# Hybrid attention/SSM layer: reordered prologue loads and transposes, retuned stream shares, longer deferral of output transposes, reordered chunk state update, interleaved tail loads

A Trainium2 kernel in Tile, reviewed for correctness before it was run.

## The reference

~~~python
import math
import jax, jax.numpy as jnp
from jax import lax
import numpy as np
D_MODEL = 1024
BATCH = 1
SEQ = 1024
DEPTH = 1
ATT_HEADS = 8
ATT_QK_DIM = 64
ATT_V_DIM = 2 * ATT_QK_DIM
ATT_QK_WIDTH = ATT_HEADS * 2 * ATT_QK_DIM
ATT_WIDTH = ATT_HEADS * ATT_V_DIM
Q_BLOCK = 128
REL_BUCKETS = 32
REL_MAX_DIST = 128
SSM_INNER = 2 * D_MODEL
SSM_HEAD_DIM = 64
SSM_HEADS = SSM_INNER // SSM_HEAD_DIM
SSM_GROUPS = 8
SSM_HEADS_PER_GROUP = SSM_HEADS // SSM_GROUPS
SSM_STATE = 128
SSM_CONV = 4
SSM_CHUNK = 256
SSM_CONV_DIM = SSM_INNER + 2 * SSM_GROUPS * SSM_STATE
N_BRANCH = 2
EPS = 1e-6
SPLITS = (ATT_QK_WIDTH, ATT_QK_WIDTH, ATT_WIDTH, ATT_WIDTH,
          SSM_INNER, SSM_CONV_DIM, SSM_HEADS, N_BRANCH * D_MODEL)
D_IN_PROJ = sum(SPLITS)
SPLIT_IDX = [int(v) for v in np.cumsum(SPLITS)[:-1]]
kernel_name = "hybrid_diffattn_mamba2_gated_parallel"
def lambda_init_fn(layer_idx):
    return 0.8 - 0.6 * math.exp(-0.3 * layer_idx)
def rmsnorm(x, g):
    xf = x.astype(jnp.float32)
    y = xf * lax.rsqrt(jnp.mean(xf * xf, axis=-1, keepdims=True) + EPS)
    return (y * g.astype(jnp.float32)).astype(x.dtype)
def group_rmsnorm(y, g, groups):
    shape = y.shape
    yg = y.reshape(*shape[:-1], groups, shape[-1] // groups).astype(jnp.float32)
    yg = yg * lax.rsqrt(jnp.mean(yg * yg, axis=-1, keepdims=True) + EPS)
    return (yg.reshape(shape) * g.astype(jnp.float32)).astype(y.dtype)
def t5_bucket(n):
    max_exact = REL_BUCKETS // 2
    nf = jnp.maximum(n, 1).astype(jnp.float32)
    large = max_exact + (jnp.log(nf / max_exact) / math.log(REL_MAX_DIST / max_exact)
                         * (REL_BUCKETS - max_exact)).astype(jnp.int32)
    large = jnp.minimum(large, REL_BUCKETS - 1)
    return jnp.where(n < max_exact, n, large)
def diff_attention(q, k, v, rel_bias, lam):
    b, s, h = q.shape[0], q.shape[1], q.shape[2]
    nblk = s // Q_BLOCK
    qb = q.reshape(b, nblk, Q_BLOCK, h, 2, ATT_QK_DIM).swapaxes(0, 1)
    k_pos = jnp.arange(s)
    scale = ATT_QK_DIM ** -0.5
    def block(args):
        i, q_i = args
        q_pos = i * Q_BLOCK + jnp.arange(Q_BLOCK)
        dist = q_pos[:, None] - k_pos[None, :]
        causal = dist >= 0
        bias = rel_bias[t5_bucket(jnp.maximum(dist, 0))]
        bias = jnp.transpose(bias, (2, 0, 1)).astype(jnp.float32)
        logits = jnp.einsum('bqhcd,bkhcd->bhcqk', q_i, k).astype(jnp.float32) * scale
        logits = logits + bias[None, :, None]
        logits = jnp.where(causal, logits, -jnp.inf)
        p = jax.nn.softmax(logits, axis=-1)
        a = p[:, :, 0] - lam * p[:, :, 1]
        return jnp.einsum('bhqk,bkhe->bqhe', a.astype(v.dtype), v)
    out = lax.map(block, (jnp.arange(nblk), qb))
    return out.swapaxes(0, 1).reshape(b, s, h, ATT_V_DIM)
def causal_depthwise_conv(u, w, bias):
    y = lax.conv_general_dilated(u, w[:, None, :].astype(u.dtype), window_strides=(1,),
                                 padding=[(SSM_CONV - 1, 0)],
                                 dimension_numbers=('NWC', 'WIO', 'NWC'),
                                 feature_group_count=u.shape[-1])
    return y + bias
def ssd_chunked_scan(xs, dt, A, Bm, Cm):
    b, s = xs.shape[0], xs.shape[1]
    pad = (-s) % SSM_CHUNK
    sp = s + pad
    nc = sp // SSM_CHUNK
    G, HG, P, N, L = SSM_GROUPS, SSM_HEADS_PER_GROUP, SSM_HEAD_DIM, SSM_STATE, SSM_CHUNK
    X = xs * dt[..., None]
    Adt = dt.astype(jnp.float32) * A.astype(jnp.float32)
    X = jnp.pad(X, ((0, 0), (0, pad), (0, 0), (0, 0)))
    Adt = jnp.pad(Adt, ((0, 0), (0, pad), (0, 0)))
    Bp = jnp.pad(Bm, ((0, 0), (0, pad), (0, 0), (0, 0)))
    Cp = jnp.pad(Cm, ((0, 0), (0, pad), (0, 0), (0, 0)))
    Xc = X.reshape(b, nc, L, G, HG, P).swapaxes(0, 1)
    Ac = Adt.reshape(b, nc, L, SSM_HEADS).swapaxes(0, 1)
    Bc = Bp.reshape(b, nc, L, G, N).swapaxes(0, 1)
    Cc = Cp.reshape(b, nc, L, G, N).swapaxes(0, 1)
    idx = jnp.arange(L)
    tril = idx[:, None] >= idx[None, :]
    def step(state, inp):
        Xk, Ak, Bk, Ck = inp
        a_cs = jnp.cumsum(Ak, axis=1)
        a_cs = a_cs.transpose(0, 2, 1).reshape(b, G, HG, L)
        seg = a_cs[..., :, None] - a_cs[..., None, :]
        Lmat = jnp.exp(jnp.where(tril, seg, -jnp.inf))
        cb = jnp.einsum('blgn,bsgn->bgls', Ck, Bk)
        y_diag = jnp.einsum('bgls,bghls,bsghp->blghp', cb, Lmat, Xk)
        y_off = jnp.einsum('blgn,bghpn,bghl->blghp', Ck, state, jnp.exp(a_cs))
        decay_to_end = jnp.exp(a_cs[..., -1:] - a_cs)
        new_state = state * jnp.exp(a_cs[..., -1])[..., None, None] + \
            jnp.einsum('bsgn,bghs,bsghp->bghpn', Bk, decay_to_end, Xk)
        return new_state, (y_diag + y_off).astype(jnp.float32)
    state0 = jnp.zeros((b, G, HG, P, N), jnp.float32)
    _, y = lax.scan(step, state0, (Xc, Ac, Bc, Cc))
    y = y.swapaxes(0, 1).reshape(b, sp, SSM_HEADS, P)
    return y[:, :s]
def setup_inputs(seed: int = 0) -> dict:
    key = jax.random.key(seed)
    ks = jax.random.split(key, 20)
    f32 = jnp.float32
    x = jax.random.normal(ks[0], (BATCH, SEQ, D_MODEL), f32)
    g_pre = 1.0 + 0.05 * jax.random.normal(ks[1], (DEPTH, D_MODEL), f32)
    w_in = jax.random.normal(ks[2], (DEPTH, D_MODEL, D_IN_PROJ), f32) * D_MODEL ** -0.5
    att_lambda_q1 = 0.1 * jax.random.normal(ks[3], (DEPTH, ATT_QK_DIM), f32)
    att_lambda_k1 = 0.1 * jax.random.normal(ks[4], (DEPTH, ATT_QK_DIM), f32)
    att_lambda_q2 = 0.1 * jax.random.normal(ks[5], (DEPTH, ATT_QK_DIM), f32)
    att_lambda_k2 = 0.1 * jax.random.normal(ks[6], (DEPTH, ATT_QK_DIM), f32)
    att_subln_g = 1.0 + 0.05 * jax.random.normal(ks[7], (DEPTH, ATT_V_DIM), f32)
    rel_bias = 0.5 * jax.random.normal(ks[8], (REL_BUCKETS, ATT_HEADS), f32)
    conv_w = jax.random.normal(ks[9], (DEPTH, SSM_CONV, SSM_CONV_DIM), f32) * SSM_CONV ** -0.5
    conv_b = 0.02 * jax.random.normal(ks[10], (DEPTH, SSM_CONV_DIM), f32)
    u = jax.random.uniform(ks[11], (DEPTH, SSM_HEADS), f32)
    dt0 = jnp.exp(u * (math.log(0.1) - math.log(0.001)) + math.log(0.001))
    dt_bias = dt0 + jnp.log(-jnp.expm1(-dt0))
    a_log = jnp.log(jax.random.uniform(ks[12], (DEPTH, SSM_HEADS), f32, 1.0, 16.0))
    d_skip = 1.0 + 0.1 * jax.random.normal(ks[13], (DEPTH, SSM_HEADS), f32)
    ssm_norm_g = 1.0 + 0.05 * jax.random.normal(ks[14], (DEPTH, SSM_INNER), f32)
    w_att_proj = jax.random.normal(ks[15], (DEPTH, ATT_WIDTH, D_MODEL), f32) * ATT_WIDTH ** -0.5
    w_ssm_proj = jax.random.normal(ks[16], (DEPTH, SSM_INNER, D_MODEL), f32) * SSM_INNER ** -0.5
    w_out = jax.random.normal(ks[17], (DEPTH, D_MODEL, D_MODEL), f32) * D_MODEL ** -0.5
    g_post = 1.0 + 0.05 * jax.random.normal(ks[18], (DEPTH, D_MODEL), f32)
    return {"x": x, "g_pre": g_pre, "w_in": w_in,
            "att_lambda_q1": att_lambda_q1, "att_lambda_k1": att_lambda_k1,
            "att_lambda_q2": att_lambda_q2, "att_lambda_k2": att_lambda_k2,
            "att_subln_g": att_subln_g, "rel_bias": rel_bias,
            "conv_w": conv_w, "conv_b": conv_b, "dt_bias": dt_bias, "a_log": a_log,
            "d_skip": d_skip, "ssm_norm_g": ssm_norm_g,
            "w_att_proj": w_att_proj, "w_ssm_proj": w_ssm_proj, "w_out": w_out,
            "g_post": g_post}
def reference(x, g_pre, w_in, att_lambda_q1, att_lambda_k1, att_lambda_q2, att_lambda_k2,
              att_subln_g, rel_bias, conv_w, conv_b, dt_bias, a_log, d_skip, ssm_norm_g,
              w_att_proj, w_ssm_proj, w_out, g_post):
    b, s, _ = x.shape
    for layer in range(DEPTH):
        lambda_init = lambda_init_fn(layer)
        h = rmsnorm(x, g_pre[layer])
        proj = h @ w_in[layer]
        q, k, v, g_att, z, xbc, dt_raw, merge_logits = jnp.split(proj, SPLIT_IDX, axis=-1)
        q = q.reshape(b, s, ATT_HEADS, 2, ATT_QK_DIM)
        k = k.reshape(b, s, ATT_HEADS, 2, ATT_QK_DIM)
        v = v.reshape(b, s, ATT_HEADS, ATT_V_DIM)
        lam = (jnp.exp(jnp.sum(att_lambda_q1[layer].astype(jnp.float32) * att_lambda_k1[layer].astype(jnp.float32)))
               - jnp.exp(jnp.sum(att_lambda_q2[layer].astype(jnp.float32) * att_lambda_k2[layer].astype(jnp.float32)))
               + lambda_init)
        o = diff_attention(q, k, v, rel_bias, lam)
        o = rmsnorm(o, att_subln_g[layer]) * (1.0 - lambda_init)
        o = o.reshape(b, s, ATT_WIDTH) * jax.nn.silu(g_att)
        y_att = o @ w_att_proj[layer]
        xbc = jax.nn.silu(causal_depthwise_conv(xbc, conv_w[layer], conv_b[layer]))
        xs, Bm, Cm = jnp.split(xbc, [SSM_INNER, SSM_INNER + SSM_GROUPS * SSM_STATE], axis=-1)
        xs = xs.reshape(b, s, SSM_HEADS, SSM_HEAD_DIM)
        Bm = Bm.reshape(b, s, SSM_GROUPS, SSM_STATE)
        Cm = Cm.reshape(b, s, SSM_GROUPS, SSM_STATE)
        dt = jax.nn.softplus((dt_raw + dt_bias[layer]).astype(jnp.float32))
        A = -jnp.exp(a_log[layer].astype(jnp.float32))
        y = ssd_chunked_scan(xs, dt.astype(xs.dtype), A, Bm, Cm)
        y = y + xs.astype(jnp.float32) * d_skip[layer].astype(jnp.float32)[:, None]
        y = y.reshape(b, s, SSM_INNER).astype(x.dtype) * jax.nn.silu(z)
        y = group_rmsnorm(y, ssm_norm_g[layer], SSM_GROUPS)
        y_ssm = y @ w_ssm_proj[layer]
        gate_att, gate_ssm = jnp.split(merge_logits, 2, axis=-1)
        mixed = jax.nn.sigmoid(gate_att) * y_att + jax.nn.sigmoid(gate_ssm) * y_ssm
        out = mixed @ w_out[layer]
        x = x + rmsnorm(out, g_post[layer])
    return x
_drawn_inputs = setup_inputs
def setup_inputs(seed=0):
    import zlib
    import numpy as np
    out = dict(_drawn_inputs(seed))
    spreads = {}
    factors = {'att_lambda_q1': 6.755,
     'att_lambda_k1': 4.907,
     'att_lambda_q2': 8.0,
     'att_subln_g': 3.522,
     'conv_b': 3.161}
    for name, (base, spread) in spreads.items():
        noise = np.random.default_rng([zlib.crc32(name.encode()), seed]).standard_normal(out[name].shape)
        drawn = base * np.exp(spread * noise) if base else spread * noise
        out[name] = __import__('jax').numpy.asarray(drawn.astype(out[name].dtype))
    for name, factor in factors.items():
        out[name] = (out[name] * factor).astype(out[name].dtype)
    return out
~~~

## The kernel before

This version passed the check below.

Parts that the change does not touch are left out, as marked.

~~~python
import math
from contextlib import ExitStack
import numpy as np
import concourse.bass as bass
import concourse.tile as tile
from concourse import mybir
from concourse._compat import with_exitstack
F32 = mybir.dt.float32
F32R = mybir.dt.float32r
I32 = mybir.dt.int32
AF = mybir.ActivationFunctionType
ALU = mybir.AluOpType
AX = mybir.AxisListType
P = 128
D = 1024
S = 1024
NT = S // P
KT = D // P
HEADS = 8
DK = 64
DV = 128
NBUCKET = 32
MAX_DIST = 128
INNER = 2048
SH = 32
SG = 8
HG = 4
PH = 64
NS = 128
CONV = 4
EPS = 1e-6
LAMBDA_INIT = 0.8 - 0.6 * math.exp(-0.3 * 0)
OQ, OK, OV, OG = 0, 1024, 2048, 3072
OZ = 4096
OX = OZ + INNER
OB = OX + INNER
OC = OB + SG * NS
ODT = OC + SG * NS
OM = ODT + SH
NEAR = 384
AHEAD = 2000
CI, CU, CM, CE = 0, 128, 256, 384
NCONST = CE + NEAR
# ... lines 44 to 63 left out
def tile_hybrid_layer(ctx: ExitStack, tc: tile.TileContext, x, g_pre, w_in, lq1, lk1, lq2, lk2,
# ... lines 65 to 70 left out
    const = ctx.enter_context(tc.tile_pool(name="const", bufs=1))
    dram = ctx.enter_context(tc.tile_pool(name="dram", bufs=1, space=bass.MemoryType.DRAM))
    small = ctx.enter_context(tc.tile_pool(name="small", bufs=4))
    psp = ctx.enter_context(tc.tile_pool(name="psp", bufs=2, space=bass.MemoryType.PSUM))
    pss = ctx.enter_context(tc.tile_pool(name="pss", bufs=2, space=bass.MemoryType.PSUM))
    pst = ctx.enter_context(tc.tile_pool(name="pst", bufs=2, space=bass.MemoryType.PSUM))
# ... lines 77 to 82 left out
    def rsqrt(v, n, name):
        y = small.tile([P, n], F32, tag=f"rs_y{n}", name=f"rsy_{name}")
        t = small.tile([P, n], F32, tag=f"rs_t{n}", name=f"rst_{name}")
# ... lines 86 to 91 left out
    def rms(ss, n, count, eps, name):
        v = small.tile([P, n], F32, tag=f"rs_v{n}", name=f"rsv_{name}")
        nc.vector.tensor_scalar(v, ss, 1.0 / count, eps, op0=ALU.mult, op1=ALU.add)
        return rsqrt(v, n, name)
    hTH = const.tile([P, KT, S], F32R, tag="hTH", name="hTH")
    hTL = const.tile([P, KT, S], F32R, tag="hTL", name="hTL")
    cst = const.tile([P, CE], F32, tag="cst", name="cst")
    ident, tri, ones = cst[:, CI:CI + P], cst[:, CU:CU + P], cst[:, CM:CM + P]
    grow = const.tile([KT + 1, P], F32, tag="grow", name="grow")
    gcol = const.tile([P, KT + 1], F32, tag="gcol", name="gcol")
    subg = const.tile([P, 1], F32, tag="subg", name="subg")
    neg_lam = const.tile([P, 1], F32, tag="neg_lam", name="neg_lam")
    near_d = dram.tile([HEADS, NEAR], F32, name="near_d")
    pe_scope = ExitStack()
    wts_scope = ExitStack()
    wts = wts_scope.enter_context(tc.tile_pool(name="wts", bufs=2))
    def load_cols(w, row0, col0, width, tag, name, off=0, wh=None, wl=None, eng=None):
        if wh is None:
            wh = wts.tile([P, KT, width], F32R, tag=tag + "h", name=name + "h")
            wl = wts.tile([P, KT, width], F32R, tag=tag + "l", name=name + "l")
        for c in range(0, width - off, P):
            n = min(P, width - off - c)
            cols = slice(off + c, off + c + n)
            for k0 in range(0, KT, 4):
                raw = wts.tile([P, 4, P], F32, tag="raw", bufs=3, name=f"{name}r{off + c}_{k0}")
# ... lines 117 to 127 left out
    def proj_T(w, half, name, rhs=None):
        wh, wl = w
        ps = psp.tile([P, 512], F32, tag="pp", name=name)
# ... lines 131 to 140 left out
    def proj_N(w, t, n, name):
        wh, wl = w
        ps = psp.tile([P, 512], F32, tag="pp", name=name)
# ... lines 144 to 146 left out
    class Stream:
        def __init__(self):
            self.jobs, self.at, self.done, self.owed = [], None, 0, 0.0
        def add(self, load, steps):
            self.jobs.append([load, steps, None])
        def load(self, i):
# ... lines 153 to 166 left out
        def step(self):
            while self.done < len(self.jobs) and not self.advance():
                pass
        def take(self, n):
            self.owed += n
            while self.owed > 0.5:
                self.step()
                self.owed -= 1.0
        def finish(self, n):
            while self.done < n:
                self.advance()
            self.owed = 0.0
    stream = Stream()
    def parameters(work):
        nc.vector.tensor_scalar(subg, gcol[:, KT:KT + 1], 0.5 * (1.0 - LAMBDA_INIT), None, op0=ALU.mult)
        lam4 = work.tile([P, 4, DK], F32, tag="lam4", name="lam4")
        for i, v in enumerate((lq1, lk1, lq2, lk2)):
            nc.sync.dma_start(lam4[:, i, :], v[0:1, :].broadcast_to([P, DK]))
        lprod = work.tile([P, 2, DK], F32, tag="lprod", name="lprod")
        nc.vector.tensor_tensor(lprod, lam4[:, 0:4:2, :], lam4[:, 1:4:2, :], op=ALU.mult)
        lsum = work.tile([P, 2], F32, tag="lsum", name="lsum")
# ... lines 188 to 191 left out
        rb = work.tile([NBUCKET + 1, HEADS], F32, tag="rb", name="rb")
        nc.sync.dma_start(rb[0:NBUCKET, :], rel_bias)
        nc.vector.memset(rb[NBUCKET:NBUCKET + 1, :], 1.0)
        onehot = work.tile([NBUCKET + 1, NEAR], F32, name="onehot")
        nc.sync.dma_start(onehot, consts[0:NBUCKET + 1, CE:])
        pb = pst.tile([P, 512], F32, tag="t", name="pb")
        nc.tensor.matmul(pb[0:HEADS, 0:NEAR], rb, onehot, start=True, stop=True)
        near_s = work.tile([HEADS, NEAR], F32, tag="near_s", name="near_s")
# ... lines 200 to 203 left out
    heads = heads_scope.enter_context(tc.tile_pool(name="heads", bufs=2))
    lo, hi = slice(0, 64), slice(64, 128)
    skew_d = dram.tile([HEADS, P, NEAR], F32, name="skew_d")
    o_d = dram.tile([HEADS, P, S], F32, name="o_d")
    y_d = dram.tile([2 * SG, P, S], F32, name="y_d")
    sig_d = dram.tile([2 * KT, P, S], F32, name="sig_d")
    mix_d = dram.tile([KT, P, S], F32, name="mix_d")
    class Head:
        def __init__(self, h):
            self.h = h
            for tag in ("qs", "kh", "kl"):
                setattr(self, tag, heads.tile([P, 2, S], F32R, tag=tag, name=f"{tag}{h}"))
            self.vv = heads.tile([P, NT, 2 * DV], F32R, tag="vv", name=f"vv{h}")
            self.gg = heads.tile([P, NT, DV], F32, tag="gg", name=f"gg{h}")
        def load_near(self):
            self.near = heads.tile([P, 256], F32, tag="near", name=f"near{self.h}")
# ... lines 220 to 234 left out
        def queries(self, w, half):
            qs = self.qs
            sl = slice(half * 512, half * 512 + 512)
            ps = yield from proj_T(w, half, f"pq{self.h}_{half}")
            with tc.high_priority(offset=AHEAD):
                nc.scalar.activation(qs[lo, 0, sl], ps[lo], AF.Copy, scale=DK ** -0.5)
                nc.scalar.activation(qs[hi, 1, sl], ps[hi], AF.Copy, scale=DK ** -0.5)
# ... lines 242 to 244 left out
        def load_values(self):
            wh = wts.tile([P, KT, 288], F32R, tag="wbh", bufs=1, name=f"wvh{self.h}")
            wl = wts.tile([P, KT, 288], F32R, tag="wbl", bufs=1, name=f"wvl{self.h}")
            load_cols(w_in, 0, OV + self.h * P, P, "", f"wv{self.h}", wh=wh, wl=wl, eng=nc.gpsimd)
            load_cols(w_in, 0, OG + self.h * P, 2 * P, "", f"wg{self.h}", off=P, wh=wh, wl=wl, eng=nc.gpsimd)
            return wh, wl
        def values(self, w):
            vv, gg = self.vv, self.gg
            for t in range(NT):
                ps = proj_N(w, t, 256, f"pv{self.h}_{t}")
                with tc.high_priority(offset=AHEAD):
                    nc.scalar.activation(vv[:, t, 0:DV], ps[:, 0:DV], AF.Copy)
                    nc.vector.tensor_tensor(vv[:, t, DV:], ps[:, 0:DV], f32(vv[:, t, 0:DV]), op=ALU.subtract)
                    nc.scalar.activation(gg[:, t, :], ps[:, DV:2 * DV], AF.Tanh, scale=0.5)
                    nc.vector.scalar_tensor_tensor(gg[:, t, :], gg[:, t, :], 1.0, ps[:, DV:2 * DV], op0=ALU.add, op1=ALU.mult)
                yield
    def both_halves(steps):
        def run(w):
            for half in range(2):
                yield from steps(w, half)
        return run
    def load_wa(w, row0, col0, name):
        return lambda: load_cols(w, row0, col0, P, "wa", name, eng=nc.gpsimd)
    def add_head(head):
        h = head.h
# ... lines 270 to 272 left out
    def add_gate(d):
        def steps(w, half):
            pg = yield from proj_T(w, half, f"pg{d}_{half}")
            th = wts.tile([P, 512], F32, tag="gt", name=f"gt{d}_{half}")
            with tc.high_priority(offset=AHEAD):
                nc.scalar.activation(th, pg, AF.Tanh, scale=0.5)
            nc.sync.dma_start(sig_d[d, :, half * 512:half * 512 + 512], th)
            yield
        stream.add(load_wa(w_in, 0, OM + d * P, f"wm{d}"), both_halves(steps))
    gate_next = iter(range(2 * KT))
    head = Head(0)
    with tc.tile_pool(name="norm", bufs=1, reuse_waits="tile") as work:
        def load_x(half):
            tiles = []
            for t in range(half * 4, half * 4 + 4):
                xt = work.tile([P, D], F32, tag="xt", bufs=6, name=f"xt{t}")
                nc.sync.dma_start(xt, x[t * P:(t + 1) * P, :])
                tiles.append(xt)
            return tiles
        xs = load_x(0)
        nc.sync.dma_start(cst, consts[:, 0:CE])
        nc.sync.dma_start(grow[0:KT, :], g_pre[0].rearrange("(k p) -> k p", p=P))
        nc.sync.dma_start(grow[KT:, :], subln_g)
        pg = pst.tile([P, 512], F32, tag="t", name="pgcol")
        nc.tensor.transpose(pg[:, 0:KT + 1], grow, ident[0:KT + 1, 0:KT + 1])
        nc.vector.tensor_copy(gcol, pg[:, 0:KT + 1])
        first = []
        for half in range(2):
            ss = small.tile([P, 4], F32, tag="ss4", name=f"ssx{half}")
            for j in range(4):
                sq = work.tile([P, D], F32, tag="sq", bufs=1, name=f"sqx{half}_{j}")
                nc.scalar.activation(sq, xs[j], AF.Square, accum_out=ss[:, j:j + 1])
            r = rms(ss, 4, D, EPS, f"x{half}")
            for j in range(4):
                if j % 2:
                    nc.scalar.activation(xs[j], xs[j], AF.Copy, scale=r[:, j:j + 1])
                else:
                    nc.vector.tensor_scalar(xs[j], xs[j], r[:, j:j + 1], None, op0=ALU.mult)
            for k in range(KT):
                if k % 4 < 2:
                    pt = pst.tile([P, 512], F32, tag="t", name=f"ptx{half}_{k}")
                elif k % 2 == 0:
                    both = pss.tile([P, 2, 512], F32, tag="s", name=f"ptx{half}_{k}")
                    pt = both[:, 0]
                else:
                    pt = both[:, 1]
                for j in range(4):
                    nc.tensor.transpose(pt[:, j * P:(j + 1) * P], xs[j][:, k * P:(k + 1) * P], ident)
                sl = slice(half * 512, half * 512 + 512)
                nc.scalar.activation(hTH[:, k, sl], pt, AF.Copy, scale=gcol[:, k:k + 1])
                nc.vector.scalar_tensor_tensor(hTL[:, k, sl], pt, gcol[:, k:k + 1], f32(hTH[:, k, sl]),
                                               op0=ALU.mult, op1=ALU.subtract)
            if half == 0:
                first = [load_cols(w_in, 0, OK, P, "wa", "wk0", eng=nc.gpsimd)]
                xs = load_x(1)
                first.append(load_cols(w_in, 0, OQ, P, "wa", "wq0", eng=nc.gpsimd))
            for _ in head.keys(first[0], half):
                pass
# ... lines 331 to 335 left out
        head.load_near()
    later = []
    def due():
        for item in list(later):
            item[0] -= 1
            if item[0] <= 0:
                later.remove(item)
                item[1]()
    class Block:
        def __init__(self, head, qb, ss):
            self.head, self.qb, self.ss = head, qb, ss
            self.nm = f"{head.h}_{qb}"
        def scores(self):
            head, qb, nm = self.head, self.qb, self.nm
            n = (qb + 1) * P
            qsl = slice(qb * P, (qb + 1) * P)
            parts, negs = [], []
            for l0 in range(0, n, 512):
                width = min(512, n - l0)
                wide = max(width, 256)
                s = pss.tile([P, 2, 512], F32, tag="s", name=f"s{nm}_{l0}")
                for m in range(2):
                    nc.tensor.matmul(s[:, m, 0:wide], head.qs[:, m, qsl], head.kh[:, m, l0:l0 + wide], start=True, stop=False)
                    nc.tensor.matmul(s[:, m, 0:wide], head.qs[:, m, qsl], head.kl[:, m, l0:l0 + wide], start=False, stop=True)
                a = max(n - 256, l0, 0)
                b = l0 + width
# ... lines 362 to 365 left out
                ng = small.tile([P, 2], F32, tag="ng", name=f"ng{nm}_{l0}")
                nc.vector.tensor_reduce(ng, s[:, :, 0:width], axis=AX.X, op=ALU.max, negate=True)
                parts.append((s, l0, width))
                negs.append(ng)
            neg = negs[0]
            if len(negs) == 2:
                neg = small.tile([P, 2], F32, tag="ng2", name=f"ngm{nm}")
                nc.vector.tensor_tensor(neg, negs[0], negs[1], op=ALU.min)
            self.p = [work.tile([P, 2, 512], F32, tag="p", bufs=4, name=f"p{nm}_{l0}") for _, l0, _ in parts]
            sums = small.tile([P, 2, 2], F32, tag="sums", name=f"sums{nm}")
# ... lines 376 to 379 left out
            den = sums[:, 0, :]
            if len(parts) == 2:
                nc.vector.tensor_tensor(den, den, sums[:, 1, :], op=ALU.add)
            self.rec = small.tile([P, 2], F32, tag="rec", name=f"rec{nm}")
            nc.vector.reciprocal(self.rec, den)
            nlam = small.tile([P, 1], F32, tag="nlam", name=f"nlam{nm}")
# ... lines 386 to 389 left out
        def weights(self):
            self.w = []
            for i, k0 in enumerate(range(0, self.qb + 1, 4)):
                m = min(4, self.qb + 1 - k0)
                ah = work.tile([P, 4, P], F32R, tag="ah", bufs=3, name=f"ah{self.nm}_{k0}")
                al = work.tile([P, 4, P], F32R, tag="al", bufs=3, name=f"al{self.nm}_{k0}")
                pt = pst.tile([P, 512], F32, tag="t", name=f"pta{self.nm}_{k0}")
                for j in range(m):
                    nc.tensor.transpose(pt[:, j * P:(j + 1) * P], self.p[i][:, 0, j * P:(j + 1) * P], ident)
                with tc.high_priority(offset=200):
                    split(ah[:, 0:m, :], al[:, 0:m, :], pt[:, 0:m * P].rearrange("p (a b) -> p a b", b=P))
                self.w += [(ah[:, j, :], al[:, j, :]) for j in range(m)]
        def output(self):
            nm, qb, vv, rec = self.nm, self.qb, self.head.vv, self.rec
            po = pst.tile([P, 512], F32, tag="t", name=f"po{nm}")
            for k, (ah, al) in enumerate(self.w):
                nc.tensor.matmul(po[:, 0:256], ah, vv[:, k, :], start=(k == 0), stop=False)
                nc.tensor.matmul(po[:, 0:256], al, vv[:, k, :], start=False, stop=(k == qb))
            self.o = work.tile([P, DV], F32, tag="o", bufs=8, name=f"o{nm}")
            sq = work.tile([P, DV], F32, tag="sqo", bufs=2, name=f"sq{nm}")
# ... lines 410 to 412 left out
    def normed(head, part, blocks, ss):
# ... lines 414 to 417 left out
        def transposed():
            pt = pst.tile([P, 512], F32, tag="t", name=f"pto{h}_{part}")
            for j, b in enumerate(blocks):
                nc.tensor.transpose(pt[:, j * P:(j + 1) * P], b.o, ident)
            oT = work.tile([P, 512], F32, tag="oT", bufs=1, name=f"oT{h}_{part}")
            nc.scalar.activation(oT, pt, AF.Copy, scale=subg)
            nc.sync.dma_start(o_d[h, :, part * 512:part * 512 + 512], oT)
        later.append([1, transposed])
    with tc.tile_pool(name="attn", bufs=2, reuse_waits="tile") as work:
        stream.finish(1)
        before = None
        shares = [2.0 + 0.7 * (qb + 1) for qb in range(NT)]
        for h in range(HEADS):
            steps = 0
            if h + 1 < HEADS:
                following = Head(h + 1)
                add_head(following)
                steps += 16
            else:
                following = None
            for _ in range(1 if h < 6 else 0 if h == 6 else 4):
                add_gate(next(gate_next))
                steps += 4
            for part in range(2):
                ss = small.tile([P, 4], F32, tag="ss4", name=f"sso{h}_{part}")
                blocks = [Block(head, part * 4 + j, ss[:, j:j + 1]) for j in range(4)]
                for j, block in enumerate(blocks):
                    n = steps * shares[part * 4 + j] / sum(shares)
                    due()
                    if before:
                        before.weights()
                        stream.take(0.2 * n)
                    block.scores()
                    stream.take(0.3 * n if before else 0.5 * n)
                    if before:
                        before.output()
                        if j == 0:
                            normed(*ended)
                    stream.take(0.5 * n)
                    before = block
                ended = (head, part, blocks, ss)
            if following:
                following.load_near()
                stream.finish(len(stream.jobs))
                head = following
        for _ in range(2):
            add_gate(next(gate_next))
        stream.finish(len(stream.jobs) - 2)
        before.weights()
        stream.take(2)
        before.output()
        normed(*ended)
        stream.take(3)
        while later:
            due()
        stream.take(1)
    heads_scope.close()
    with tc.tile_pool(name="bra", bufs=2, reuse_waits="tile") as work:
        rhs = []
        for i in range(HEADS):
            th = work.tile([P, S], F32R, tag="rh", bufs=HEADS, name=f"oTh{i}")
            tl = work.tile([P, S], F32R, tag="rl", bufs=HEADS, name=f"oTl{i}")
            nc.sync.dma_start(f32(tl), o_d[i])
            split(th, tl, f32(tl))
            rhs.append((th, tl))
        def att_steps(d):
            def steps(w, half):
                sl = slice(half * 512, half * 512 + 512)
                th = work.tile([P, 512], F32, tag="th", name=f"tha{d}_{half}")
# ... lines 487 to 490 left out
                yield
            return both_halves(steps)
        for d in range(KT):
            stream.add(load_wa(w_att, 0, d * P, f"wpa{d}"), att_steps(d))
        stream.finish(len(stream.jobs))
    ssm_scope = ExitStack()
    scon = ssm_scope.enter_context(tc.tile_pool(name="scon", bufs=1, reuse_waits="tile"))
    dtb = scon.tile([P, SH], F32, tag="dtb", name="dtb")
    nc.sync.dma_start(dtb, dt_bias[0:1, :].broadcast_to([P, SH]))
    aneg = scon.tile([P, SH], F32, tag="aneg", name="aneg")
# ... lines 501 to 503 left out
    dsk = scon.tile([P, SH], F32, tag="dsk", name="dsk")
    nc.sync.dma_start(dsk, d_skip[0:1, :].broadcast_to([P, SH]))
    NCT = (INNER + 2 * SG * NS) // P
    cw = scon.tile([P, CONV * NCT], F32, tag="cw", name="cw")
    cg = scon.tile([P, NCT + 2 * SG], F32, tag="cg", name="cg")
    rows = scon.tile([P, 2, P], F32, tag="rows", name="rows")
    nc.sync.dma_start(rows[:, 0, :], conv_w.rearrange("j (n p) -> (j n) p", p=P))
    nc.sync.dma_start(rows[0:NCT, 1, :], conv_b[0].rearrange("(n p) -> n p", p=P))
    nc.sync.dma_start(rows[NCT:NCT + 2 * SG, 1, :], ssm_g[0].rearrange("(n p) -> n p", p=P))
    def parameter_columns():
        pw = pst.tile([P, 512], F32, tag="t", name="pw")
        nc.tensor.transpose(pw[:, 0:P], rows[:, 0, :], ident)
        nc.tensor.transpose(pw[:, P:P + NCT + 2 * SG], rows[0:NCT + 2 * SG, 1, :], ident[0:NCT + 2 * SG, 0:NCT + 2 * SG])
        nc.vector.tensor_scalar(cw, pw[:, 0:P], 0.5, None, op0=ALU.mult)
        nc.vector.tensor_scalar(cg[:, 0:NCT], pw[:, P:P + NCT], 0.5, None, op0=ALU.mult)
        nc.vector.tensor_copy(cg[:, NCT:], pw[:, P + NCT:P + NCT + 2 * SG])
    cw3 = cw.rearrange("p (j n) -> p j n", j=CONV)
    cb, gss = cg[:, 0:NCT], cg[:, NCT:]
    dtr = scon.tile([P, NT, SH], F32, tag="dtr", name="dtr")
    dts = scon.tile([P, NT, SH], F32, tag="dts", name="dts")
    acs = scon.tile([P, NT, SH], F32, tag="acs", name="acs")
    eacs = scon.tile([P, NT, SH], F32, tag="eacs", name="eacs")
    elast = scon.tile([P, NT, SH], F32, tag="elast", name="elast")
    dend = scon.tile([P, NT, SH], F32, tag="dend", name="dend")
    arow_d = dram.tile([SH, S], F32, name="arow_d")
    def steps_and_decays():
        n = NT * SH
        flat = lambda t: t.rearrange("p a b -> p (a b)")
        e, z, q = (work.tile([P, n], F32, tag="v", bufs=10, name=f"sp_{i}") for i in "ezq")
# ... lines 533 to 545 left out
        adt = work.tile([P, NT, SH], F32, tag="v", bufs=10, name="adt")
        nc.vector.tensor_tensor(adt, dts, aneg[:, None, :].broadcast_to([P, NT, SH]), op=ALU.mult)
        yield
        pa = pst.tile([P, 512], F32, tag="t", name="pacs")
        nc.tensor.matmul(pa[:, 0:n], tri, flat(adt), start=True, stop=True)
        nc.vector.tensor_copy(flat(acs), pa[:, 0:n])
        pl = pst.tile([P, 512], F32, tag="t", name="plast")
# ... lines 553 to 559 left out
        pr = pss.tile([P, 2, 512], F32, tag="s", name="parow")
        for c in range(NT):
            nc.tensor.transpose(pr[0:SH, c // 4, (c % 4) * P:(c % 4 + 1) * P], acs[:, c, :], ident)
        ar = work.tile([SH, S], F32, tag="sz", name="ar_s")
# ... lines 564 to 566 left out
    class Group:
        def __init__(self, g):
            self.g = g
            self.xT = work.tile([P, 2, S], F32, tag="xT", name=f"xT{g}")
            self.bT = work.tile([P, S], F32, tag="bT", name=f"bT{g}")
            self.cT = work.tile([P, S], F32, tag="cT", name=f"cT{g}")
# ... lines 573 to 581 left out
        def load_z(self):
            g = self.g
            wh = wts.tile([P, KT, 288], F32R, tag="wbh", bufs=1, name=f"wzh{g}")
            wl = wts.tile([P, KT, 288], F32R, tag="wbl", bufs=1, name=f"wzl{g}")
# ... lines 586 to 589 left out
        def gate(self, w):
            g = self.g
            zw = 256 + (SH if g == 0 else 0)
            self.sz = work.tile([P, NT, 256], F32, tag="sz", name=f"sz{g}")
            for t in range(NT):
                ps = proj_N(w, t, zw, f"pz{g}_{t}")
                th = work.tile([P, 256], F32, tag="thz", bufs=2, name=f"thz{g}_{t}")
# ... lines 597 to 602 left out
        def conv_silu(self, ct, dst, name):
            def run(w):
                before = None
                for half in range(2):
                    ps = yield from proj_T(w, half, f"pu{name}_{half}")
                    out_h = dst[:, half * 512:half * 512 + 512]
                    u = work.tile([P, CONV - 1 + 512], F32, tag="u", bufs=3, name=f"u{name}_{half}")
# ... lines 610 to 619 left out
                    nc.vector.scalar_tensor_tensor(out_h, u[:, 0:512], 1.0, out_h, op0=ALU.add, op1=ALU.mult)
                    before = u
                    yield
            return run
    def b4(ap):
        return ap[:, :, None].broadcast_to([P, HG, PH])
    def v4(ap):
        return ap.rearrange("p (a b) -> p a b", a=HG)
    class Chunk:
        def __init__(self, group, c, ss):
            self.group, self.c, self.ss = group, c, ss
            self.nm = f"{group.g}_{c}"
            self.tok = slice(c * P, (c + 1) * P)
            self.hs = slice(group.g * HG, (group.g + 1) * HG)
        def load(self):
            self.mt = work.tile([P, HG, P], F32, tag="mt", bufs=4, name=f"mt{self.nm}")
            nc.sync.dma_start(self.mt, bass.AP(arow_d.tensor, arow_d.offset + self.group.g * HG * S + self.c * P,
                                               [[0, P], [S, HG], [1, P]]))
        def prepare(self):
            g, c, nm, tok, hs, mt = self.group, self.c, self.nm, self.tok, self.hs, self.mt
            more = c < NT - 1
            px = pst.tile([P, 512], F32, tag="t", name=f"px{nm}")
            for i in range(2):
                nc.tensor.transpose(px[:, i * P:(i + 1) * P], g.xT[:, i, tok], ident)
            if more:
                nc.tensor.transpose(px[:, 256:384], g.bT[:, tok], ident)
            nc.tensor.matmul(px[:, 384:512], g.bT[:, tok], g.cT[:, tok], start=True, stop=True)
            n = 384 if more else 256
            self.xb = work.tile([P, 384], F32, tag="xb", bufs=3, name=f"xb{nm}")
            nc.scalar.activation(self.xb[:, 0:n], px[:, 0:n], AF.Copy)
            xs = v4(self.xb[:, 0:256])
            self.xdt = work.tile([P, 256], F32, tag="xdt", bufs=3, name=f"xdt{nm}")
            self.v = work.tile([P, 256], F32, tag="v", bufs=10, name=f"v{nm}")
            if more:
                self.xe = work.tile([P, 256], F32, tag="xe", bufs=3, name=f"xe{nm}")
                nc.vector.tensor_tensor(v4(self.xe), xs, b4(dend[:, c, hs]), op=ALU.mult)
            nc.vector.tensor_tensor(v4(self.xdt), xs, b4(dts[:, c, hs]), op=ALU.mult)
            nc.gpsimd.tensor_tensor(v4(self.v), xs, b4(dsk[:, hs]), op=ALU.mult)
            cbm = work.tile([P, P], F32, tag="cbm", name=f"cbm{nm}")
            nc.vector.tensor_tensor(cbm, px[:, 384:512], tri, op=ALU.mult)
# ... lines 660 to 663 left out
        def advance(self, state):
            g, c, nm, tok, hs, mt, v = self.group, self.c, self.nm, self.tok, self.hs, self.mt, self.v
            pd = pss.tile([P, 2, 512], F32, tag="s", name=f"pd{nm}")
            new = None
            if c < NT - 1:
                nc.tensor.matmul(pd[:, 1, 256:512], self.xb[:, 256:384], self.xe, start=True, stop=True)
                new = work.tile([P, 256], F32, tag="state", name=f"st{nm}")
                if c == 0:
                    nc.vector.tensor_copy(new, pd[:, 1, 256:512])
                else:
                    nc.gpsimd.tensor_tensor(v4(new), v4(state), b4(elast[:, c, hs]), op=ALU.mult)
                    nc.vector.tensor_tensor(new, pd[:, 1, 256:512], new, op=ALU.add)
            for i in range(HG):
                nc.tensor.matmul(pd[:, 0, i * PH:(i + 1) * PH], mt[:, i, :], self.xdt[:, i * PH:(i + 1) * PH],
                                 start=True, stop=True)
            if c > 0:
                nc.tensor.matmul(pd[:, 1, 0:256], g.cT[:, tok], state, start=True, stop=True)
            nc.vector.tensor_tensor(v, pd[:, 0, 0:256], v, op=ALU.add)
            if c > 0:
                yo = work.tile([P, 256], F32, tag="yo", name=f"yo{nm}")
                nc.vector.tensor_tensor(v4(yo), v4(pd[:, 1, 0:256]), b4(eacs[:, c, hs]), op=ALU.mult)
                nc.vector.tensor_tensor(v, v, yo, op=ALU.add)
            nc.vector.tensor_tensor(v, v, g.sz[:, c, :], op=ALU.mult)
            sq = work.tile([P, 256], F32, tag="sqy", bufs=1, name=f"sqy{nm}")
            nc.scalar.activation(sq, v, AF.Square, accum_out=self.ss)
            return new
    def finish(g, part, chunks, ss):
        r = rms(ss, 4, 256, 4.0 * EPS, f"y{g}_{part}")
        for j, ch in enumerate(chunks):
            nc.vector.tensor_scalar(ch.v, ch.v, r[:, j:j + 1], None, op0=ALU.mult)
        def transposed():
            for i in range(2):
                pt = pst.tile([P, 512], F32, tag="t", name=f"pty{g}_{part}_{i}")
                for j, ch in enumerate(chunks):
                    nc.tensor.transpose(pt[:, j * P:(j + 1) * P], ch.v[:, i * P:(i + 1) * P], ident)
                yT = work.tile([P, 512], F32, tag="yT", name=f"yT{g}_{part}_{i}")
                ct = 2 * g + i
                nc.scalar.activation(yT, pt, AF.Copy, scale=gss[:, ct:ct + 1])
                nc.sync.dma_start(y_d[ct, :, part * 512:part * 512 + 512], yT)
        later.append([1, transposed])
    with tc.tile_pool(name="ssm", bufs=2, reuse_waits="tile") as work:
        groups = [Group(0)]
        groups[0].add_z()
        groups[0].add()
        n0 = len(stream.jobs) - 5
        stream.finish(n0 + 1)
        parameter_columns()
        decays = steps_and_decays()
        next(decays)
        stream.finish(n0 + 2)
        next(decays)
        stream.finish(n0 + 3)
        next(decays)
        stream.finish(n0 + 5)
        chunks = [(g, c) for g in range(SG) for c in range(NT)]
        made, squares = {}, {}
        def chunk(i):
            if i not in made:
                g, c = chunks[i]
                if c % 4 == 0:
                    squares[g, c // 4] = small.tile([P, 4], F32, tag="ss4", name=f"ssy{g}_{c // 4}")
                made[i] = Chunk(groups[g], c, squares[g, c // 4][:, c % 4:c % 4 + 1])
            return made[i]
        state = None
        for i, (g, c) in enumerate(chunks):
            if c == 0:
                start = len(stream.jobs)
                if g + 1 < SG:
                    groups.append(Group(g + 1))
                    groups[g + 1].add()
                    groups[g + 1].add_z()
                    steps = 24
                else:
                    for d in gate_next:
                        add_gate(d)
                    steps = 4 * (len(stream.jobs) - start)
            if i == 0:
                for j in range(3):
                    chunk(j).load()
                stream.take(3)
                chunk(0).prepare()
                stream.take(1)
                chunk(1).prepare()
                steps -= 4
            due()
            state = chunk(i).advance(state if c else None)
            if c % 4 == 3:
                finish(g, c // 4, [chunk(i - 3 + j) for j in range(4)], squares[g, c // 4])
            stream.take(0.4 * steps / NT)
            if i + 3 < len(chunks):
                chunk(i + 3).load()
            if i + 2 < len(chunks):
                if c == 6 and g + 1 < SG:
                    stream.finish(start + 4)
                chunk(i + 2).prepare()
            stream.take(0.6 * steps / NT)
            if c == NT - 1:
                stream.finish(len(stream.jobs))
        while later:
            due()
    ssm_scope.close()
    wts_scope.close()
    with tc.tile_pool(name="fin", bufs=2, reuse_waits="tile") as work:
        woH = const.tile([P, KT, D], F32R, tag="hTH", name="woH")
        woL = const.tile([P, KT, D], F32R, tag="hTL", name="woL")
        def load_tail(w, row0, col0, name):
            wh = work.tile([P, KT, P], F32R, tag="wah", bufs=4, name=name + "h")
            wl = work.tile([P, KT, P], F32R, tag="wal", bufs=4, name=name + "l")
            for k0 in range(0, KT, 4):
                raw = work.tile([P, 4, P], F32, tag="raw", bufs=3, name=f"{name}r{k0}")
                r0 = row0 + k0 * P
                nc.sync.dma_start(raw, w[r0:r0 + 4 * P, col0:col0 + P].rearrange("(k p) c -> p k c", p=P))
                split(wh[:, k0:k0 + 4, :], wl[:, k0:k0 + 4, :], raw, nc.gpsimd if k0 else nc.vector)
            return wh, wl
        def load_ssm(half, d):
            return lambda: (load_tail(w_ssm, 0, d * P, f"wp0_{half}_{d}"), load_tail(w_ssm, D, d * P, f"wp1_{half}_{d}"))
        mixes = {}
        rhs = {}
        def load_rhs(half):
            sl = slice(half * 512, half * 512 + 512)
            rhs[half] = []
            for i in range(2 * SG):
                th = work.tile([P, 512], F32R, tag="rh", bufs=2 * SG, name=f"yT{half}_h{i}")
                tl = work.tile([P, 512], F32R, tag="rl", bufs=2 * SG, name=f"yT{half}_l{i}")
                nc.sync.dma_start(f32(tl), y_d[i, :, sl])
                split(th, tl, f32(tl), nc.gpsimd if i % 2 else nc.vector)
                rhs[half].append((th, tl))
        def ssm_steps(half, d):
            def steps(ws):
                sl = slice(half * 512, half * 512 + 512)
                nm = f"{half}_{d}"
                if d == 0:
                    mixes[half] = [(work.tile([P, 4, 512], F32R, tag=f"mixH{i}", bufs=1, name=f"mixH{i}_{half}"),
                                    work.tile([P, 4, 512], F32R, tag=f"mixL{i}", bufs=1, name=f"mixL{i}_{half}")) for i in range(2)]
                th = work.tile([P, 512], F32, tag="th", name=f"th{nm}")
                nc.sync.dma_start(th, sig_d[KT + d, :, sl])
                mx = work.tile([P, 512], F32, tag="mx", name=f"mx{nm}")
                nc.sync.dma_start(mx, mix_d[d, :, sl])
                py = psp.tile([P, 512], F32, tag="pp", name=f"pys{nm}")
# ... lines 803 to 811 left out
                if half == 0:
                    for c in range(0, D, 512):
                        raw = work.tile([P, 512], F32, tag="raw", bufs=3, name=f"wor{d}_{c}")
                        nc.sync.dma_start(raw, w_out[d * P:(d + 1) * P, c:c + 512])
                        split(woH[:, d, c:c + 512], woL[:, d, c:c + 512], raw, nc.gpsimd if c else nc.vector)
            return steps
        def out_block(half, j):
            t = half * 4 + j
            tok = slice(j * P, (j + 1) * P)
            mix = mixes[half]
            ys = [work.tile([P, 512], F32, tag="ys", bufs=4, name=f"yo{t}_{c}") for c in range(2)]
            ss = small.tile([P, 2], F32, tag="ss2", name=f"sse{t}")
            for c in range(2):
                cs = slice(c * 512, c * 512 + 512)
                ps = psp.tile([P, 512], F32, tag="pp", name=f"pout{t}_{c}")
# ... lines 827 to 829 left out
                sq = work.tile([P, 512], F32, tag="mx", name=f"sqe{t}_{c}")
                nc.scalar.activation(sq, ps, AF.Square, accum_out=ss[:, c:c + 1])
            s1 = small.tile([P, 1], F32, tag="ss1", name=f"ss1e{t}")
            nc.vector.tensor_tensor(s1, ss[:, 0:1], ss[:, 1:2], op=ALU.add)
            r = rms(s1, 1, D, EPS, f"e{t}")
            for c in range(2):
                cs = slice(c * 512, c * 512 + 512)
                xt = work.tile([P, 512], F32, tag="th", name=f"xr{t}_{c}")
# ... lines 838 to 840 left out
        gpost = work.tile([P, D], F32, tag="gpost", bufs=1, name="gpost")
        for half in range(2):
            for d in range(KT):
                stream.add(load_ssm(half, d), ssm_steps(half, d))
        n0 = len(stream.jobs) - 2 * KT
        stream.load(n0)
        load_rhs(0)
        stream.finish(n0 + KT)
        nc.sync.dma_start(gpost, g_post[0:1, :].broadcast_to([P, D]))
        load_rhs(1)
        for j in range(4):
            out_block(0, j)
        stream.finish(n0 + 2 * KT)
        for j in range(4):
            out_block(1, j)
    pe_scope.close()
_INS = ["x", "g_pre", "w_in", "att_lambda_q1", "att_lambda_k1", "att_lambda_q2", "att_lambda_k2", "att_subln_g",
        "rel_bias", "conv_w", "conv_b", "dt_bias", "a_log", "d_skip", "ssm_norm_g", "w_att_proj", "w_ssm_proj",
        "w_out", "g_post"]
def kernel(**inputs):
# ... lines 861 to 864 left out
    given = {name: np.ascontiguousarray(inputs[name]) for name in _INS}
    given["consts"] = shape_constants()
    for name, a in given.items():
        arrays[f"in_{name}"] = a
        args.append(nc.dram_tensor(f"in_{name}", a.shape, mybir.dt.from_np(a.dtype), kind="ExternalInput").ap())
    out = nc.dram_tensor("out_0", (1, S, D), F32, kind="ExternalOutput").ap()
    with tile.TileContext(nc) as tc:
        tile_hybrid_layer(tc, *args, out)
    r = _run(nc, [arrays], core_ids=[0])
    return r.results[0]["out_0"]
~~~

## The change

The change aims to shorten the critical path without altering the arithmetic. Constants load on the ACT queue ahead of x, and the paired PSUM transposes are issued before their evacuations. Background projection work is redistributed across attention blocks and the SSM tail, and output transposes wait one more block. The recurrent state update gets scheduling priority after the chunk's matmuls, and second-half `y_d` tiles load between output blocks.

~~~diff
--- before.py
+++ after.py
@@ -288,12 +288,12 @@
                 xt = work.tile([P, D], F32, tag="xt", bufs=6, name=f"xt{t}")
                 nc.sync.dma_start(xt, x[t * P:(t + 1) * P, :])
                 tiles.append(xt)
             return tiles
+        nc.scalar.dma_start(cst, consts[:, 0:CE])
+        nc.scalar.dma_start(grow[0:KT, :], g_pre[0].rearrange("(k p) -> k p", p=P))
+        nc.scalar.dma_start(grow[KT:, :], subln_g)
         xs = load_x(0)
-        nc.sync.dma_start(cst, consts[:, 0:CE])
-        nc.sync.dma_start(grow[0:KT, :], g_pre[0].rearrange("(k p) -> k p", p=P))
-        nc.sync.dma_start(grow[KT:, :], subln_g)
         pg = pst.tile([P, 512], F32, tag="t", name="pgcol")
         nc.tensor.transpose(pg[:, 0:KT + 1], grow, ident[0:KT + 1, 0:KT + 1])
         nc.vector.tensor_copy(gcol, pg[:, 0:KT + 1])
         first = []
@@ -307,22 +307,26 @@
                 if j % 2:
                     nc.scalar.activation(xs[j], xs[j], AF.Copy, scale=r[:, j:j + 1])
                 else:
                     nc.vector.tensor_scalar(xs[j], xs[j], r[:, j:j + 1], None, op0=ALU.mult)
-            for k in range(KT):
-                if k % 4 < 2:
-                    pt = pst.tile([P, 512], F32, tag="t", name=f"ptx{half}_{k}")
-                elif k % 2 == 0:
-                    both = pss.tile([P, 2, 512], F32, tag="s", name=f"ptx{half}_{k}")
-                    pt = both[:, 0]
-                else:
-                    pt = both[:, 1]
+            def transposed(k, pt):
                 for j in range(4):
                     nc.tensor.transpose(pt[:, j * P:(j + 1) * P], xs[j][:, k * P:(k + 1) * P], ident)
+            def put(k, pt):
                 sl = slice(half * 512, half * 512 + 512)
                 nc.scalar.activation(hTH[:, k, sl], pt, AF.Copy, scale=gcol[:, k:k + 1])
                 nc.vector.scalar_tensor_tensor(hTL[:, k, sl], pt, gcol[:, k:k + 1], f32(hTH[:, k, sl]),
                                                op0=ALU.mult, op1=ALU.subtract)
+            for k in range(0, KT, 4):
+                for i in range(2):
+                    pt = pst.tile([P, 512], F32, tag="t", name=f"ptx{half}_{k + i}")
+                    transposed(k + i, pt)
+                    put(k + i, pt)
+                both = pss.tile([P, 2, 512], F32, tag="s", name=f"ptx{half}_{k + 2}")
+                for i in range(2):
+                    transposed(k + 2 + i, both[:, i])
+                for i in range(2):
+                    put(k + 2 + i, both[:, i])
             if half == 0:
                 first = [load_cols(w_in, 0, OK, P, "wa", "wk0", eng=nc.gpsimd)]
                 xs = load_x(1)
                 first.append(load_cols(w_in, 0, OQ, P, "wa", "wq0", eng=nc.gpsimd))
@@ -421,13 +425,13 @@
                 nc.tensor.transpose(pt[:, j * P:(j + 1) * P], b.o, ident)
             oT = work.tile([P, 512], F32, tag="oT", bufs=1, name=f"oT{h}_{part}")
             nc.scalar.activation(oT, pt, AF.Copy, scale=subg)
             nc.sync.dma_start(o_d[h, :, part * 512:part * 512 + 512], oT)
-        later.append([1, transposed])
+        later.append([2, transposed])
     with tc.tile_pool(name="attn", bufs=2, reuse_waits="tile") as work:
         stream.finish(1)
         before = None
-        shares = [2.0 + 0.7 * (qb + 1) for qb in range(NT)]
+        shares = [1.5 + 0.8 * (qb + 1) for qb in range(NT)]
         for h in range(HEADS):
             steps = 0
             if h + 1 < HEADS:
                 following = Head(h + 1)
@@ -445,16 +449,16 @@
                     n = steps * shares[part * 4 + j] / sum(shares)
                     due()
                     if before:
                         before.weights()
-                        stream.take(0.2 * n)
+                        stream.take(0.1 * n)
                     block.scores()
-                    stream.take(0.3 * n if before else 0.5 * n)
+                    stream.take(0.3 * n if before else 0.4 * n)
                     if before:
                         before.output()
                         if j == 0:
                             normed(*ended)
-                    stream.take(0.5 * n)
+                    stream.take(0.6 * n)
                     before = block
                 ended = (head, part, blocks, ss)
             if following:
                 following.load_near()
@@ -466,12 +470,12 @@
         before.weights()
         stream.take(2)
         before.output()
         normed(*ended)
-        stream.take(3)
+        stream.take(4)
         while later:
             due()
-        stream.take(1)
+        stream.finish(len(stream.jobs))
     heads_scope.close()
     with tc.tile_pool(name="bra", bufs=2, reuse_waits="tile") as work:
         rhs = []
         for i in range(HEADS):
@@ -664,21 +668,23 @@
         def advance(self, state):
             g, c, nm, tok, hs, mt, v = self.group, self.c, self.nm, self.tok, self.hs, self.mt, self.v
             pd = pss.tile([P, 2, 512], F32, tag="s", name=f"pd{nm}")
             new = None
-            if c < NT - 1:
-                nc.tensor.matmul(pd[:, 1, 256:512], self.xb[:, 256:384], self.xe, start=True, stop=True)
-                new = work.tile([P, 256], F32, tag="state", name=f"st{nm}")
-                if c == 0:
-                    nc.vector.tensor_copy(new, pd[:, 1, 256:512])
-                else:
-                    nc.gpsimd.tensor_tensor(v4(new), v4(state), b4(elast[:, c, hs]), op=ALU.mult)
-                    nc.vector.tensor_tensor(new, pd[:, 1, 256:512], new, op=ALU.add)
             for i in range(HG):
                 nc.tensor.matmul(pd[:, 0, i * PH:(i + 1) * PH], mt[:, i, :], self.xdt[:, i * PH:(i + 1) * PH],
                                  start=True, stop=True)
+            if c < NT - 1:
+                nc.tensor.matmul(pd[:, 1, 256:512], self.xb[:, 256:384], self.xe, start=True, stop=True)
             if c > 0:
                 nc.tensor.matmul(pd[:, 1, 0:256], g.cT[:, tok], state, start=True, stop=True)
+            if c < NT - 1:
+                new = work.tile([P, 256], F32, tag="state", name=f"st{nm}")
+                with tc.high_priority(offset=200):
+                    if c == 0:
+                        nc.vector.tensor_copy(new, pd[:, 1, 256:512])
+                    else:
+                        nc.gpsimd.tensor_tensor(v4(new), v4(state), b4(elast[:, c, hs]), op=ALU.mult)
+                        nc.vector.tensor_tensor(new, pd[:, 1, 256:512], new, op=ALU.add)
             nc.vector.tensor_tensor(v, pd[:, 0, 0:256], v, op=ALU.add)
             if c > 0:
                 yo = work.tile([P, 256], F32, tag="yo", name=f"yo{nm}")
                 nc.vector.tensor_tensor(v4(yo), v4(pd[:, 1, 0:256]), b4(eacs[:, c, hs]), op=ALU.mult)
@@ -699,9 +705,9 @@
                 yT = work.tile([P, 512], F32, tag="yT", name=f"yT{g}_{part}_{i}")
                 ct = 2 * g + i
                 nc.scalar.activation(yT, pt, AF.Copy, scale=gss[:, ct:ct + 1])
                 nc.sync.dma_start(y_d[ct, :, part * 512:part * 512 + 512], yT)
-        later.append([1, transposed])
+        later.append([2, transposed])
     with tc.tile_pool(name="ssm", bufs=2, reuse_waits="tile") as work:
         groups = [Group(0)]
         groups[0].add_z()
         groups[0].add()
@@ -735,9 +741,9 @@
                     steps = 24
                 else:
                     for d in gate_next:
                         add_gate(d)
-                    steps = 4 * (len(stream.jobs) - start)
+                    steps = 4 * (len(stream.jobs) - start) - 6
             if i == 0:
                 for j in range(3):
                     chunk(j).load()
                 stream.take(3)
@@ -756,12 +762,14 @@
                 if c == 6 and g + 1 < SG:
                     stream.finish(start + 4)
                 chunk(i + 2).prepare()
             stream.take(0.6 * steps / NT)
-            if c == NT - 1:
+            if c == NT - 1 and g + 1 < SG:
                 stream.finish(len(stream.jobs))
+        stream.take(3)
         while later:
             due()
+        stream.finish(len(stream.jobs))
     ssm_scope.close()
     wts_scope.close()
     with tc.tile_pool(name="fin", bufs=2, reuse_waits="tile") as work:
         woH = const.tile([P, KT, D], F32R, tag="hTH", name="woH")
@@ -778,12 +786,12 @@
         def load_ssm(half, d):
             return lambda: (load_tail(w_ssm, 0, d * P, f"wp0_{half}_{d}"), load_tail(w_ssm, D, d * P, f"wp1_{half}_{d}"))
         mixes = {}
         rhs = {}
-        def load_rhs(half):
+        def load_rhs(half, tiles):
             sl = slice(half * 512, half * 512 + 512)
-            rhs[half] = []
-            for i in range(2 * SG):
+            rhs.setdefault(half, [])
+            for i in tiles:
                 th = work.tile([P, 512], F32R, tag="rh", bufs=2 * SG, name=f"yT{half}_h{i}")
                 tl = work.tile([P, 512], F32R, tag="rl", bufs=2 * SG, name=f"yT{half}_l{i}")
                 nc.sync.dma_start(f32(tl), y_d[i, :, sl])
                 split(th, tl, f32(tl), nc.gpsimd if i % 2 else nc.vector)
@@ -843,14 +851,14 @@
             for d in range(KT):
                 stream.add(load_ssm(half, d), ssm_steps(half, d))
         n0 = len(stream.jobs) - 2 * KT
         stream.load(n0)
-        load_rhs(0)
+        load_rhs(0, range(2 * SG))
         stream.finish(n0 + KT)
         nc.sync.dma_start(gpost, g_post[0:1, :].broadcast_to([P, D]))
-        load_rhs(1)
         for j in range(4):
             out_block(0, j)
+            load_rhs(1, range(4 * j, 4 * j + 4))
         stream.finish(n0 + 2 * KT)
         for j in range(4):
             out_block(1, j)
     pe_scope.close()
~~~

## The check

The check is the build for the chip, then a run in the instruction-level simulator with its race detector on. The run must end, and the outputs must be finite and agree with the reference within bounds. The ways it can end:

A. it passes
B. a data race: two accesses to the same memory (SBUF, PSUM or DRAM) that nothing orders, a PSUM bank conflict among them
C. a semaphore race: a wait that different increments can meet, or an increment or clear that is not ordered with a wait and can change what the wait sees
D. deadlock or hang: instructions wait on each other for ever, whether the build finds the cycle, the simulator stops, or the run times out
E. NaN or inf turns up in an output or on the way
F. wrong values: finite, but they differ from the reference by more than the check allows
G. a read of memory that was never written or still holds another tile's data, or an access out of bounds
H. the build refuses the kernel: no space, an operand or instruction that the hardware rules do not allow, or a check of the builder such as low-precision accumulation
I. the chip stops the program with an error

## The review, before the run

**Deferred SSM transposes and the `v` ring (least trusted).** `later.append([2, transposed])` keeps four `ch.v` tiles alive longer, and tag `v` has `bufs=10`.
- `finish` runs in iteration i with c%4 == 3. The `due()` at i+1 lowers the count to 1, and the one at the start of i+2 emits the transposes.
- `chunk(i + 2).prepare()` has by then produced `v` up to chunk i+3. The live tiles are i-3..i+3, which is seven of ten.
- `v` of chunk i+7 is the first to reuse the slot of chunk i-3, and its write comes after the transposes in code order. No slot cycle forms.
- `r` from `rms` is consumed inside `finish`, so its ring is unaffected.

**Deferred attention transposes.** `normed` runs at j=0 of the next part, and the transposes now come out at the `due()` of j=2. By then five `o` tiles have been written (four old, one new), against `bufs=8`.

**Draining `later`.** Both `while later: due()` loops run while their `work` pool is open, and a count of 2 drains in two calls. The closures therefore never see a rebound pool. `o_d` and `y_d` are complete in code order before their readers.

**`advance` and PSUM.** `pd` spans two banks.
- In bank 1 the state product writes columns 256:512, then the y_off product writes 0:256, both with `start=True, stop=True`. The second start clears bits and not data, as the Trainium skill's "PSUM — Partial Sum Buffer" says, and nothing accumulates there. Bank 0 already used this pattern with four starts.
- DVE reads of bank 1 now follow both matmuls in code order, and Tile serialises same-bank pairs.
- c=0 reads only 256:512, and c=7 reads only 0:256. No unwritten column is read.

**`state` ring (pool default `bufs=2`).** The new state at c takes the slot of the state from c-2. That tile's readers are the y_off matmul and the gpsimd multiply of chunk c-1, both emitted earlier and neither needing the new tile. `high_priority` changes choice among ready work, not these dependencies.

**Stream accounting.**
- The attention fractions are 0.1+0.3+0.6, or 0.4+0.6 for the first block; each sums to 1.
- Head h+1's `vv` and `gg` reuse h-1's slots, last read in `before.output()` and `normed` at j=0. The steps taken before that are 0.4·20·2.3/40.8 ≈ 0.45. The 16 steps budgeted per head match two four-step projections plus eight value steps. Even if values came first, finishing the stream per head limits early work to about one step; the unchanged head order previously took about 0.66.
- Gates: 6+0+4+2 = 12 before the SSM, so four remain. `4 * (len(stream.jobs) - start) - 6` is 10, then `take(3)`, then `finish` completes 16.
- Every gate finishes before `wts_scope.close()`, before `woH` takes the `hTH` slot and before its own row of `sig_d` is read.

**Prologue.** k=0,4 with offsets 0..3 covers all eight k-tiles. `transposed` and `put` are called at once, so `xs` and `half` hold the current half; `xs = load_x(1)` comes later. The names inside `normed` and `finish` are local. Both halves of `both` are written before being read. PSUM stays at 2+4+2 = 8 banks.

**Scalar DMAs.** "DMA: Bandwidth & Descriptors" in the Trainium skill has ACT and SP both as HWDGE issuers. The two `grow` writes cover disjoint rows, and Tile orders them before the transpose.

**Tail.** `load_rhs(1, range(4 * j, 4 * j + 4))` over j=0..3 appends indices 0..15 in order. The `rh`/`rl` slots (16 each) were last read by half-0 steps, complete after `stream.finish(n0 + KT)`. Half-1 steps run after all 16 are loaded, and `mixes[1]` is written after every `out_block(0, j)`.

**Numerics.** Operands, dtypes and per-element arithmetic order are unchanged.

The remaining risk lies in elided lines such as `Stream.advance` and in scheduler behaviour under the new priority. `stream.finish(len(stream.jobs))` at the end of the list was already used, so the prefetch bound holds.

Chances: A 93%, B 1%, C 0.5%, D 2.5%, E 0.5%, F 1%, G 0.5%, H 0.7%, I 0.3%.

Forecast: A

## The result

The version passed the check. It also gave the right result on a Trainium2 chip.

## Which parts matter

Each of these was run through the same check:

- the change without its part at lines 325 to 429 (from `if half == 0:`) of the kernel before: was refused by the build ("  line 869, in kernel: with tile.TileContext(nc) as tc:")
- the change without its part at lines 470 to 681 (from `stream.take(3)`) of the kernel before: passed the check

## Why

**What the runs decide.** The version passed the check and gave the right result on a Trainium2 chip. Without the part at lines 470 to 681 it also passed. That part holds `stream.take(4)`, the `stream.finish(len(stream.jobs))` before `heads_scope.close()`, and the new order in `advance`. None of it is therefore needed for correctness; it only has to be harmless.

Without the part at lines 325 to 429 the build refused the kernel at `with tile.TileContext(nc) as tc:`. That part appears to include the new loop inserted before `if half == 0:`, the count in `later.append([2, transposed])` and the new `shares`. With the loop gone, `transposed` and `put` are defined but never called, so nothing fills `hTH` and `hTL` for the projections. This reading comes from the code. The tool text shows only one line, so it proves neither that cause nor that the deferral or the shares were needed.

**Prologue.** `for k in range(0, KT, 4)` with offsets 0 to 3 covers k = 0 to 7. The helpers read `xs` and `half` when called, and all calls for the first half come before `xs = load_x(1)`. Deferring one of those past that line would have transposed the wrong half (not run).

**SSM deferral.** `finish` runs in trip i with `c % 4 == 3`. The `due()` at i+1 lowers the count to 1, and the one at i+2 emits the transposes. By then `prepare` has run up to chunk i+3, so tiles i-3 to i+3 are live: seven of the ten slots of tag `v`. Chunk i+7 is the first that needs a slot freed by chunks i-3 to i, and its `prepare` comes in trip i+5, after the transposes. A count of 6 would put that write before them in code order; whether the scheduler would still find an order is not run.

**Attention deferral.** `normed` runs at j = 0 and the transposes come out at j = 2, when five of the eight `o` tiles are in use. Both `while later:` loops run inside their own pool. If a closure outlived its pool, `work` would name a later one and `o_d` or `y_d` would be read before it was complete (not run).

**`advance`.** In bank 1 the state product fills columns 256:512 and the y_off product fills 0:256, each with `start=True, stop=True`. A start clears written-bits, not data, and neither group accumulates. The VectorE reads of that bank come after both matmuls in code order. `state` has two slots, and the readers of the slot being reused are the matmul and, where there is one, the multiply of an earlier chunk.

**Gate steps.** Twelve of the sixteen gates are added before the SSM phase. The last group budgets 4·4 − 6 = 10 steps, `stream.take(3)` adds three, and the new `stream.finish(len(stream.jobs))` completes the rest before `wts_scope.close()`. Limiting the old finish to `g + 1 < SG` without adding this one would leave gate work for after that close (not run).

**Tail.** `load_rhs(1, range(4 * j, 4 * j + 4))` appends tiles 0 to 15 in order because of `rhs.setdefault(half, [])`. Keeping `rhs[half] = []` would have left only the last four (not run). The half-0 readers of the sixteen slots are issued before `stream.finish(n0 + KT)` returns.

**Not settled.** All or most of the bodies of `Stream.advance`, `keys` and `proj_T` are left out above, so prefetch order rests on the passing runs. No run isolates the deferral, the shares, the scalar-queue loads or the tail.

## On a chip

A chip run was made and was right, so the values are not in doubt for that run. The Trainium skill's PSUM page says two engines in one bank and quadrant at once can give wrong data, near the edge of the overlap even without an error. The check counts an unordered PSUM bank conflict as a data race and none was reported; the protection is that Tile serialises accesses to one bank of a tensor.

## The review in hindsight

The forecast of A was right. The part it marked as least trusted was counting the longer deferral against its ring: "The live tiles are i-3..i+3, which is seven of ten", followed by the check that chunk i+7 writes only after the transposes in code order. The same count for `o`, five of eight, closed the attention side.

The stream totals were worked out rather than assumed: 10, then `take(3)`, then a `finish` that completes the 16. That shows the finish removed from the last group is replaced before `wts_scope.close()`.

The review put its remaining doubt partly on "scheduler behaviour under the new priority". The run without lines 470 to 681, which also lacks that priority, passed too, so the priority is not what the pass depends on. No real flaw in the argument shows.

## What to carry to other kernels

When a change defers work that reads ring tiles, count the tiles alive at the moment the deferred reads are issued and compare that with `bufs`. Then check that the first reuse comes after those reads in code order. When a loop body is split into helpers, or a drain is moved, confirm that every call and every final drain is still there. Read a leave-one-part-out failure with care: a part that holds the calls but not the definitions can break the build without saying anything about the other edits in it.
